# A change to a kernel

A Trainium2 kernel in Tile for eight cores. Each change is traced through the code before it is run; then its result is given, and at the end why.

## The inputs

From the reference program:

~~~python
D_MODEL = 1024
BATCH = 1
SEQ = 256
DEPTH = 2
HEAD_DIM = 64
HEADS_A = 8
HEADS_B = 8
HEADS_C = 8
WIDTH = HEADS_A * HEAD_DIM
N_BRANCH = 3
ROPE_DIM = HEAD_DIM // 4
ROPE_THETA = 500000.0
MOBA_BLOCK = 256
MOBA_TOPK = 3
MOBA_Q_CHUNK = 32
IDX_HEADS = 8
IDX_DIM = 64
DSA_TOPK_MAX = 256
Q_BLOCK = 128
RMS_EPS = 1e-6
SECTION_SIZES = (
    WIDTH, WIDTH, WIDTH, WIDTH,
    WIDTH, WIDTH, WIDTH, WIDTH,
    WIDTH, WIDTH, WIDTH, WIDTH,
    IDX_HEADS * IDX_DIM, IDX_DIM, IDX_HEADS,
    HEADS_C,
    N_BRANCH * D_MODEL,
)
D_IN = sum(SECTION_SIZES)
SPLIT_POINTS = tuple(int(v) for v in np.cumsum(SECTION_SIZES)[:-1])
kernel_name = "hybrid_moba_dsa_fox_gated_trunk"
_drawn_inputs = setup_float32
def setup_float32(seed: int = 0) -> dict:
    key = jax.random.key(0)
    ks = jax.random.split(key, 8)
    x = jax.random.normal(ks[0], (BATCH, SEQ, D_MODEL), jnp.float32)
    norm_gain = 1.0 + 0.05 * jax.random.normal(ks[1], (DEPTH, D_MODEL), jnp.float32)
    w_in = jax.random.normal(ks[2], (DEPTH, D_MODEL, D_IN), jnp.float32) * D_MODEL ** -0.5
    forget_bias = 3.0 + 0.5 * jax.random.normal(ks[3], (DEPTH, HEADS_C), jnp.float32)
    w_branch = jax.random.normal(ks[4], (DEPTH, N_BRANCH, WIDTH, D_MODEL), jnp.float32) * WIDTH ** -0.5
    w_out = jax.random.normal(ks[5], (DEPTH, D_MODEL, D_MODEL), jnp.float32) * (0.5 * D_MODEL ** -0.5)
    final_gain = 1.0 + 0.05 * jax.random.normal(ks[6], (D_MODEL,), jnp.float32)
    return {"x": x, "norm_gain": norm_gain, "w_in": w_in, "forget_bias": forget_bias,
            "w_branch": w_branch, "w_out": w_out, "final_gain": final_gain}
def setup_float32(seed=0):
    import zlib
    import numpy as np
    out = dict(_drawn_inputs(seed))
    spreads = {}
    factors = {'norm_gain': 4.025}
    for name, (base, spread) in spreads.items():
        noise = np.random.default_rng([zlib.crc32(name.encode()), seed]).standard_normal(out[name].shape)
        drawn = base * np.exp(spread * noise) if base else spread * noise
        out[name] = __import__('jax').numpy.asarray(drawn.astype(out[name].dtype))
    for name, factor in factors.items():
        out[name] = (out[name] * factor).astype(out[name].dtype)
    return out
def setup_inputs():
    return {k: jnp.asarray(v).astype(jnp.bfloat16) for k, v in setup_float32(0).items()}
~~~

## The kernel

This version passes the check below. Parts that the changes do not touch are left out, as marked.

~~~python
import math
import numpy as np
import ml_dtypes
import concourse.bass as bass
import concourse.tile as tile
from concourse import mybir
from concourse.masks import make_identity
F32 = mybir.dt.float32
BF = mybir.dt.bfloat16
F16 = mybir.dt.float16
ALU = mybir.AluOpType
ACT = mybir.ActivationFunctionType
AX = mybir.AxisListType
NEG = -1.0e30
MARK = -3.0e38
EPS = 1e-6
def input_shard_spec():
    c8 = ("core_a", "core_b", "hbm")
    return {
        "w_branch": (None, None, None, c8),
        "w_out": (None, None, c8),
        "forget_bias": (None, c8),
        "final_gain": (c8,),
    }
def _tables():
    pos = np.arange(256, dtype=np.float32)
    inv = np.power(np.float32(500000.0), -np.arange(0, 16, 2, dtype=np.float32) / np.float32(16)).astype(np.float32)
    ang = (pos[None, :] * inv[:, None]).astype(np.float32)
    c, s = np.cos(ang).astype(np.float32), np.sin(ang).astype(np.float32)
    C = np.ones((64, 256), np.float32)
    S = np.zeros((64, 256), np.float32)
# ... lines 32 to 35 left out
    eye = np.eye(128, dtype=np.float32)
    le = (i[None, :] <= i[:, None]).astype(np.float32)
    biasq = np.where(le > 0, 0.0, NEG)
    biast = biasq.T
    tri = -1.0 * (i[:, None] <= i[None, :])
    full = -1.0 * np.ones((128, 128))
    perm = np.zeros((128, 128), np.float32)
    perm[[32 * (k // 32) + ((k % 32 + 8) % 16 if k % 32 < 16 else k % 32) for k in range(128)], i] = 1
    bfc = np.concatenate([eye, eye, biasq, biast, tri, full, NEG * eye, perm], 1).astype(np.float32)
    Z = np.zeros((128, 144), np.float32)
# ... lines 46 to 48 left out
    for r in range(8):
        for b, (qo, ko) in enumerate([(128, 0), (128, 128), (0, 0)]):
            for p in range(16):
# ... lines 52 to 54 left out
                cz[r, 32 * b + p, 128:256] = fut
    return rope, bfc, fc, cz
def kernel(tc, ins, outs):
    with tc.manual_schedule():
        _kernel(tc, ins, outs)
def _kernel(tc, ins, outs):
    nc = tc.nc
    out = outs[0]
    V, A, PE, G = nc.vector, nc.scalar, nc.tensor, nc.gpsimd
# ... lines 64 to 72 left out
    RS = 0.125 ** 0.5
    from contextlib import ExitStack
    from itertools import chain
    with ExitStack() as es:
# ... lines 77 to 83 left out
        g16 = cst.tile([8, 128], BF, name="g16")
        nc.scalar.dma_start(out=g16[:], in_=ins["norm_gain"][0].rearrange("(k p) -> k p", p=128))
        eye = cst.tile([128, 128], BF, name="eye")
        make_identity(nc, eye[:])
        xn = sb.tile([128, 2, 1024], BF, name="xn")
        for j in range(2):
            nc.sync.dma_start(out=xn[:, j, :], in_=x_in[128 * j:128 * j + 128, :])
        fc = cst.tile([128, 273], F32, name="fc")
        bfc = cst.tile([128, 8, 128], BF, name="bfc")
        I1, I2 = bfc[:, 0, :], bfc[:, 0:2, :].rearrange("p a b -> p (a b)")
        BQ, BT = bfc[:, 2, :], bfc[:, 3, :]
        TRI = bfc[:, 4, :]
        TRIF = bfc[:, 4:6, :].rearrange("p a b -> p (a b)")
        FUL = bfc[:, 5, :]
        NEGI = bfc[:, 6, :]
        PERM = bfc[:, 7, :]
        I32, ONE1 = fc[:, 0:128], fc[:, 272:273]
        rope = cst.tile([128, 512], F32, name="rope")
# ... lines 102 to 105 left out
        KI, WI, FI, MG = 6656, 6720, 6728, 6736
        WT, WN, WM, WB, WO = [], [], [], [], []
        own = {}
        def weights(l):
            WT.append(wp.tile([128, 8, 4, 128], BF, name=f"wt{l}"))
            WN.append(wp.tile([128, 8, 386], BF, name=f"wn{l}"))
            WM.append(wp.tile([128, 8, 3, 128], BF, name=f"wm{l}"))
            WB.append(wp.tile([128, 3, 4, 128], BF, name=f"wb{l}"))
            WO.append(wp.tile([128, 8, 128], BF, name=f"wo{l}"))
# ... lines 115 to 118 left out
        def load(dst, src, gate=False):
            if gate:
                G.memset(dst if len(dst.shape) == 2 else dst[:, 0], 0.0)
            nc.sync.dma_start(out=dst, in_=src)
        def sect(l, off, n, dyn=True):
            W = w_in[l].rearrange("(k p) c -> p k c", p=128)
            return W[:, :, bass.ds(pid * n + off, n)] if dyn else W[:, :, off:off + n]
        def load_a(l, gate=False):
            load(WT[l][:, :, 0, 0:64], sect(l, offs["qi"], 64), gate)
            if l:
                load(WT[l][:, :, 0, 64:128], sect(l, KI, 64, False))
        def load_c(l, gate=False):
            load(WT[l][:, :, 1, 0:64], sect(l, offs["qC"], 64), gate)
            load(WT[l][:, :, 1, 64:128], sect(l, offs["kC"], 64))
        def load_wf(l):
            with nc.allow_non_contiguous_dma("two columns"):
                load(WN[l][:, :, 192:193], sect(l, WI, 1))
                load(WN[l][:, :, 193:194], sect(l, FI, 1))
        def load_qk(l, t, gate=False):
            for h, c in enumerate("AB"):
                load(WT[l][:, :, 2 + t, 64 * h:64 * h + 64], sect(l, offs["qk"[t] + c], 64), gate and h == 0)
        def load_vg(l, lo, hi, gate=False):
            for n in range(lo, hi):
                c = 64 * n + 2 * (n // 3)
                load(WN[l][:, :, c:c + 64], sect(l, offs["vg"[n // 3] + "ABC"[n % 3]], 64), gate and n == lo)
        def load_m(l, n, gate=False):
            load(WM[l][:, :, n, :], sect(l, MG + 1024 * n, 128), gate)
        def load_b(l, gate=False):
            load(WB[l][:], w_br[l].rearrange("n (p a) c -> p n a c", a=4), gate)
        def load_o(l, gate=False):
            load(WO[l][:], w_o[l].rearrange("(k p) c -> p k c", p=128), gate)
# ... lines 150 to 158 left out
        own["fb"] = cst.tile([128, 2], BF, name="fb")
        with nc.allow_non_contiguous_dma("tiny"):
            load(own["fb"][:], ins["forget_bias"].rearrange("l o -> o l").to_broadcast([128, 2]))
        own["cz"] = cst.tile([80, 256], F32, name="cz")
# ... lines 163 to 166 left out
        def load_small():
            own["xo"] = sb.tile([128, 2, 128], BF, name="xo")
            load(own["xo"][:], x_in[:, bass.ds(pid * 128, 128)].rearrange("(j p) d -> p j d", p=128))
            with nc.allow_non_contiguous_dma("tiny"):
                own["g1"] = cst.tile([128, 1], BF, name="g1")
                load(own["g1"][:], ins["norm_gain"][1:2, bass.ds(pid * 128, 128)].rearrange("o p -> p o"))
                own["fg"] = cst.tile([128, 128], BF, name="fg")
                load(own["fg"][:], ins["final_gain"].rearrange("(o p) -> o p", o=1).to_broadcast([128, 128]))
        D = {}
        shared = []
        def dst(name, shape, dt):
            D[name] = sb.tile(shape, dt, name="d_" + name)
            shared.append(D[name][64:128] if name[:2] == "qi" else D[name][:])
# ... lines 180 to 185 left out
        for j in range(2):
            for n in ("mg0", "ml0", "mg1", "fx"):
                dst(f"{n}{j}", [128, 8, 128], F16)
            D[f"fs{j}"] = sb.tile([128, 9], F32, name=f"d_fs{j}")
# ... lines 190 to 194 left out
        with tc.collective(replica_groups=groups, shared_outs=shared, sems=nsem) as cc:
            sems = dict(zip([*D.keys(), "xh1", "xl1", "oB01", "oB11", "oA11"], cc.sems))
            def send(name, src, half=None, **kw):
                d = D[name][:, 0:8] if name[:2] == "fs" else D[name][:] if half is None else D[name][:, :, 128 * half:128 * half + 128]
                sem = sems[name + "1" if half else name]
                inc = cc.remote_dma_broadcast_einops(d, src, remote_sem=sem, **kw)
                cc.wait_inc(sem, inc, acquire=[d])
            mhalf = cst.tile([128, 2], F32, name="mhalf")
            G.memset(mhalf[:], -0.5)
            thr = cst.tile([80, 1], F32, name="thr")
# ... lines 205 to 207 left out
            hb = cst.tile([48, 64], F32, name="hb")
            G.memset(hb[:], 0.0)
            t16s = {}
            for n in "ABC":
                t16s[n] = cst.tile([128, 2, 128], F16, name="t16" + n)
# ... lines 213 to 216 left out
            for l in range(2):
                VH = sb.tile([128, 2, 3, 65], F16, name=f"VH{l}")
                G.memset(VH[:, :, :, 64:65], 1.0)
                VHs.append(VH)
            I16 = cst.tile([128, 128], F16, name="I16")
            G.tensor_copy(I16[:], eye[:])
            eye2 = cst.tile([128, 128], BF, name="eye2")
            G.tensor_scalar(eye2[:], eye[:], 2.0, None, ALU.mult)
            wz = cst.tile([128, 256], BF, name="wz")
            V.memset(wz[:], 0.0)
            wa = cst.tile([1, 8], F32, name="wa")
            V.memset(wa[:], 0.0)
            A.activation(wa[:], wa[:], ACT.Exp)
            def warm(p, n):
                for _ in range(n):
                    PE.matmul(p[:], wz[:, 128:256], wz[:, 0:p.shape[1]], start=True, stop=True, skip_group_check=True)
            XH = sb.tile([128, 8, 256], BF, name="XH0")
            XL = sb.tile([128, 8, 256], BF, name="XL0")
            ss = sb.tile([128, 2], F32, name="ss0")
            p_a0 = pj.tile([128, 256], F32, name="pj", tag="pj")
            warm(p_a0, 11)
            mm = lambda o, lt, rr, st=False, sp=False: PE.matmul(o, lt, rr, start=st, stop=sp, skip_group_check=True)
            H = [slice(128 * j, 128 * j + 128) for j in range(2)]
            gp = pn.tile([128, 8], BF, name="pn", tag="pn")
            PE.transpose(gp[:], g16[:], eye[0:8, 0:8])
            gTf = cst.tile([128, 8], F32, name="gTf")
            A.activation(gTf[:], gp[:], ACT.Copy)
            junk = tmp.tile([128, 1024], BF, name="junk", bufs=2)
            V.scalar_tensor_tensor(junk[:], xn[:, 0, :], 1.0, xn[:, 0, :], ALU.mult, ALU.mult, accum_out=ss[:, 0:1])
            p_b0 = pj.tile([128, 256], F32, name="pj", tag="pj")
            for k in range(8 + 3):
                if k < 8:
                    pt = pa.tile([128, 256], BF, name="at", tag="at")
# ... lines 250 to 260 left out
            junk = tmp.tile([128, 1024], BF, name="junk", bufs=2)
            A.activation(junk[:], xn[:, 1, :], ACT.Square, accum_out=ss[:, 1:2])
            def norm_r(l, ss_ap):
                ms = sb.tile([128, 2], F32, name=f"ms{l}")
                if l == 1:
                    A.activation(ms[:], ss_ap, ACT.Copy, scale=1.0 / 1024, bias=EPS)
                else:
                    G.tensor_scalar(ms[:], ss_ap, 1.0 / 1024, EPS, ALU.mult, ALU.add)
                r = sb.tile([128, 2], F32, name=f"r{l}")
                G.tensor_tensor(r[:], ms[:], mhalf[:], ALU.pow)
                return r
            def parts(l, r):
                r2 = sb.tile([128, 2, 2], BF, name=f"r2{l}")
                G.tensor_copy(r2[:, 0], r[:])
                G.tensor_tensor(r2[:, 1], r[:], r2[:, 0], ALU.subtract)
                return r2
            fbf = cst.tile([128, 2], F32, name="fbf")
            for l in range(2):
                hp = l == 0
                wt, wn, wm, wb, wo = WT[l], WN[l], WM[l], WB[l], WO[l]
                if l == 1:
                    XH, XL = D["xh"], D["xl"]
                VH = VHs[l]
                def proj_t(t, two, mid=None, p=None, half=8):
                    p = p or pj.tile([128, 256], F32, name="pj", tag="pj")
                    X = (XH, XL) if two else (XH,)
                    w = wt[:, :, t, :] if t < 4 else wm[:, :, t - 4, :]
                    n = 8 * len(X)
                    for i in range(n):
                        if i == half and mid:
                            mid()
                        mm(p[:], w[:, i % 8, :], X[i // 8][:, i % 8, :], i == 0, i == n - 1)
                    return p
                st = {}
                r = None
                sh = tmp.tile([128, 256], F32, name="sh", tag="sh")
                u = tmp.tile([128, 256], F32, name="u", tag="u")
                rb = sb.tile([128, 256], F32, name=f"rb{l}")
                rh = sb.tile([128, 2], F32, name=f"rh{l}")
                rk = sb.tile([80, 128], F32, name=f"rk{l}")
                Cr = sb.tile([128, 256], F32, name=f"Cr{l}")
                Sr = sb.tile([128, 256], F32, name=f"Sr{l}")
                TA = sb.tile([128, 2, 256], F16, name=f"TA{l}")
                TC = sb.tile([64, 2, 2, 256], F16, name=f"TC{l}")
                TQ = sb.tile([128, 2, 256], F16, name=f"TQ{l}")
                TK = sb.tile([128, 2, 256], F16, name=f"TK{l}")
                uc = tmp.tile([64, 2, 256], F32, name="uc", tag="uc", bufs=1)
                wf = sb.tile([128, 2], F32, name=f"wf{l}")
                z = sb.tile([128, 2], F32, name=f"z{l}")
                az = sb.tile([128, 2], F32, name=f"az{l}")
                lf = sb.tile([128, 2], F32, name=f"lf{l}")
                lh = sb.tile([128, 2, 2], F16, name=f"lh{l}")
                rw = sb.tile([128, 2, 256], F32, name=f"rw{l}")
                wk = [sb.tile([80, 128], F32, name=f"wk{l}{i}") for i in range(3)]
                VL = sb.tile([128, 2, 3, 64], F16, name=f"VL{l}") if hp else None
                sg = sb.tile([128, 2, 3, 64], F32, name=f"sg{l}")
                qd, wd = D[f"qi{l}"], D[f"w{l}"]
                cz1 = own["cz"][:, 128:256]
                def spread_r():
                    rbp = pn.tile([128, 256], F32, name="pn", tag="pn")
                    for j in range(2):
                        for h in range(2):
                            mm(rbp[:, H[j]], r2[:, h, j:j + 1].to_broadcast([128, 128]), eye[:], h == j == 0, h == j == 1)
                    return rbp
                def rope_a(p, lo=0):
                    c = slice(lo, lo + p.shape[1])
                    V.stream_shuffle(sh[:, c], p[:], swap)
                    V.tensor_tensor(u[:, c], p[:], rope[:, c], ALU.mult)
                    V.tensor_tensor(sh[:, c], sh[:, c], rope[:, 256 + lo:256 + c.stop], ALU.mult)
                    V.tensor_tensor(TA[:, 0, c], u[:, c], sh[:, c], ALU.add)
                    E = G if c.stop < 256 else V
                    us = tmp.tile([128, 256], F32, name="us", tag="us", bufs=2)
                    E.tensor_tensor(us[:, c], u[:, c], sh[:, c], ALU.add)
                    E.tensor_tensor(TA[:, 1, c], us[:, c], TA[:, 0, c], ALU.subtract)
                    if c.stop < 256:
                        return
                    inc = cc.remote_dma_broadcast_einops(qd[64:128], TA[0:64].rearrange("q h (j s p) -> q h j s p", j=2, s=8),
                                                         remote_sem=sems[f"qi{l}"], rearrange="R q h j S p -> S q h j R p")
                    cc.wait_inc(sems[f"qi{l}"], inc, acquire=[qd[64:128]])
                def tables(rbp):
                    A.activation(rb[:], rbp[:], ACT.Copy, scale=RS)
                    if not hp:
                        G.tensor_copy(rk[:], rb[0:80, 0:128])
                        G.tensor_copy(rk[32:48], rb[32:48, 128:256])
                    else:
                        G.tensor_scalar(rh[:], r[:], 0.5, None, ALU.mult)
                    G.tensor_tensor(Cr[:], rb[:], rope[:, 0:256], ALU.mult)
                    if hp:
# ... lines 349 to 351 left out
                    else:
                        G.tensor_tensor(Sr[:], rb[:], rope[:, 256:512], ALU.mult)
                        G.tensor_scalar(rh[:], r[:], 0.5, None, ALU.mult)
                def qk_c(p):
                    for h in range(2):
                        V.tensor_tensor(uc[:, h, :] if hp else TC[:, 0, h], p[64 * h:64 * h + 64], rb[64 * h:64 * h + 64], ALU.mult)
                    if hp:
                        A.activation(TC[:, 0], uc[:], ACT.Copy)
                def send_w(cols):
                    for j in range(2):
                        if not (hp and j == 0):
                            V.tensor_copy(wf[:, j:j + 1], cols[j][:, 0:1])
                    send(f"w{l}", wf[:], rearrange="R (S p) j -> S (R p) j")
                def forget(cols):
                    if l == 0:
                        V.tensor_copy(fbf[:], own["fb"][:])
                    for j in range(2 if l == 0 else 0):
                        V.tensor_scalar(z[:, j:j + 1], cols[j][:, 1:2], r[:, j:j + 1], fbf[:, l:l + 1], ALU.mult, ALU.add)
                    A.activation(az[:], z[:], ACT.Abs)
                    A.activation(az[:], az[:], ACT.Exp, scale=-1.0)
                    A.activation(az[:], az[:], ACT.Ln, bias=1.0)
                def forget_end():
                    V.scalar_tensor_tensor(lf[:], z[:], 0.0, az[:], ALU.min, ALU.subtract)
                    yield
                    V.tensor_copy(lh[:, 0], lf[:])
                    yield
                    if not hp:
                        return
                    V.tensor_tensor(lh[:, 1], lf[:], lh[:, 0], ALU.subtract)
                    yield
                def roped(p, th):
                    sh = tmp.tile([128, 256], F32, name="shp", tag="shp", bufs=2)
                    pc = tmp.tile([128, 256], F32, name="pc", tag="pc", bufs=2)
                    V.stream_shuffle(sh[:], p[:], swap)
                    A.activation(pc[:], p[:], ACT.Copy)
                    G.tensor_tensor(pc[:], pc[:], Cr[:], ALU.mult)
                    yield
                    V.tensor_tensor(sh[:], sh[:], Sr[:], ALU.mult)
                    G.tensor_tensor(pc[:], pc[:], sh[:], ALU.add)
                    A.activation(th[:, 0, :], pc[:], ACT.Copy)
                    if hp:
                        G.tensor_tensor(th[:, 1, :], pc[:], th[:, 0, :], ALU.subtract)
                    yield
                def roped_pe(p, th):
                    pc = tmp.tile([128, 256], F16, name="pch", tag="pch", bufs=2)
                    A.activation(pc[:], p[:], ACT.Copy)
                    yield
                    rot = pa.tile([128, 256], F32, name="at", tag="at")
                    mm(rot[:], PERM, pc[:], True, True)
                    sh = tmp.tile([128, 256], F32, name="shp", tag="shp", bufs=2)
                    A.activation(sh[:], rot[:], ACT.Copy)
                    G.tensor_tensor(th[:, 1, :], pc[:], Cr[:], ALU.mult)
                    G.tensor_tensor(sh[:], sh[:], Sr[:], ALU.mult)
                    G.tensor_tensor(th[:, 0, :], th[:, 1, :], sh[:], ALU.add)
                    yield
                def idx():
                    for j in (1, 0):
                        n = 128 * (j + 1)
                        p = pa.tile([128, 256], F32, name="at", tag="at")
                        for i, (a, b) in enumerate([(0, 0), (0, 1), (1, 0)]):
                            PE.matmul(p[:, 0:n], qd[:, a, j, :, :].rearrange("q r p -> q (r p)"), TA[:, b, 0:n], start=i == 0, stop=i == 2)
                        V.tensor_scalar(rw[:, j, 0:n], p[:, 0:n], 0.0, wd[:, j:j + 1], ALU.max, ALU.mult)
                def sel():
                    isc = pa.tile([80, 128], F32, name="at", tag="at")
                    mm(isc[:], I1[0:80, 0:80], own["czb"][:], True)
                    for b, (j, ko) in enumerate([(1, 0), (1, 128), (0, 0)]):
                        mm(isc[:], fc[:, 128 + 64 - 32 * b:128 + 144 - 32 * b], rw[:, j, ko:ko + 128], False, b == 2)
                    V.tensor_tensor(wk[0][:], isc[:], rk[:], ALU.mult)
                def natural(p, j, lo, hi, mid=None, at=4):
                    X = (XH, XL) if hp else (XH,)
                    n = 8 * len(X)
                    for i in range(n):
                        if i == at and mid:
                            mid()
                        mm(p[:, 0:hi - lo], X[i // 8][:, i % 8, 128 * j:128 * j + 128], wn[:, i % 8, lo:hi], i == 0, i == n - 1)
                def values(p, j, hi=True, lo=True):
                    pv = p[:, 0:192].rearrange("t (n d) -> t n d", n=3)
                    if hi:
                        A.activation(VH[:, j, :, 0:64], pv, ACT.Copy, scale=r[:, j:j + 1])
                    if hp and lo:
                        V.scalar_tensor_tensor(VL[:, j], pv, r[:, j:j + 1], VH[:, j, :, 0:64], ALU.mult, ALU.subtract)
                def silu(g, j):
                    th = tmp.tile([128, 192], F32, name="thg", tag="thg")
                    gr = tmp.tile([128, 192], F32, name="gr", tag="gr")
                    A.activation(th[:], g, ACT.Tanh, scale=rh[:, j:j + 1])
                    A.activation(gr[:], g, ACT.Copy, scale=rh[:, j:j + 1])
                    if hp or j == 0:
                        G.tensor_scalar(th[:], th[:], 1.0, None, ALU.add)
                    else:
                        return lambda: V.scalar_tensor_tensor(sg[:, j].rearrange("t n d -> t (n d)"), th[:], 1.0, gr[:], ALU.add, ALU.mult)
                    mul = lambda: G.tensor_tensor(sg[:, j].rearrange("t n d -> t (n d)"), th[:], gr[:], ALU.mult)
                    if hp or j == 0:
                        mul()
                    return mul
                m64 = sb.tile([80, 64], F32, name=f"m64{l}")
                plan = {}
                def topk():
                    cur = 0
                    for step in range(15):
                        m8 = m64[:, 8 * (step // 2):8 * (step // 2) + 8]
                        if step % 2 == 0:
                            V.max(out=m8, in_=wk[cur][:])
                        else:
                            nx = 1 if cur != 1 else 2
                            V.match_replace(out=wk[nx][:], in_to_replace=m8, in_values=wk[cur][:], imm_value=MARK)
                            cur = nx
                        next(plan.get(step, iter(())), None)
                        yield
                tk = topk()
                MK = D[f"mk{l}"]
                class Head:
                    def __init__(s, n, Q, K, b):
                        s.n, s.Q, s.K, s.b, s.e, s.h = n, Q, K, b, b + 64, "ABC".index(n)
                        s.rc = None
                    def bias(s):
                        S = s.S = pa.tile([128, 384], F32, name="at", tag="at")
                        mm(S[:, 0:128], I1, BQ, True)
                        mm(S[:, 256:384], I1, BQ)
                        if s.n == "C":
                            for h in range(2 if hp else 1):
                                l0 = lh[:, h, 0:1].to_broadcast([128, 128])
                                l1 = lh[:, h, 1:2].to_broadcast([128, 128])
                                mm(S[:, 0:128], l0, TRI)
                                mm(S[:, 128:384], l0, TRIF)
                                mm(S[:, 256:384], l1, TRI)
                    def scores(s):
                        Q, K, b, e, n = s.Q, s.K, s.b, s.e, s.n
                        pool = (pn, "pn") if hp else (pj, "pj")
                        new = lambda: pool[0].tile([128, 384], F32, name=pool[1], tag=pool[1])
                        S = s.S = new() if n == "B" else s.S
                        parts = [(0, 0), (0, 1), (1, 0)] if hp else [(0, 0)]
                        for a, c in parts if n != "B" else parts[:1]:
                            mm(S[:, 0:128], Q[b:e, c, 0:128], K[b:e, a, 0:128], n == "B" and (a, c) == (0, 0))
                            yield
                            mm(S[:, 128:384], Q[b:e, c, 128:256], K[b:e, a, 0:256])
                            yield
                        if n != "B":
                            return
                        T = s.T = new()
                        st = True
                        for a, c in parts:
                            mm(T[:, 0:256], K[b:e, a, 0:128], Q[b:e, c, 0:256], st)
                            yield
                            mm(T[:, 256:384], K[b:e, a, 128:256], Q[b:e, c, 128:256])
                            yield
                            st = False
                    def mask(s, part=3):
                        S, T = s.S, s.T
                        if part & 1:
                            mm(S[:, 0:128], NEGI, MK[:, 2, :])
                            mm(S[:, 128:384], NEGI, MK[:, 0:2, :].rearrange("q b k -> q (b k)"), False, True)
                        if not part & 2:
                            return
                        mm(T[:, 0:128], MK[:, 2, :], NEGI)
                        mm(T[:, 128:256], MK[:, 0, :], NEGI)
                        mm(T[:, 256:384], MK[:, 1, :], NEGI)
                    def rowmax(s):
                        S = s.S
                        nm = tmp.tile([128, 2], BF, name="nm", tag="nm") if s.n == "B" else tmp.tile([128, 2], F32, name="nmf", tag="nmf")
                        s.nm = nm
                        with nc.allow_low_precision("row max in bf16"):
                            V.tensor_reduce(nm[:, 0:1], S[:, 0:128], AX.X, ALU.max, negate=True)
                            yield
                            V.tensor_reduce(nm[:, 1:2], S[:, 128:384], AX.X, ALU.max, negate=True)
                            yield
                    def rowmax_pieces(s):
                        s.nm = tmp.tile([128, 2], F32, name="nmf", tag="nmf")
                        pm = tmp.tile([128, 6], F32, name="pm", tag="pm", bufs=1)
                        for i in range(6):
                            V.tensor_reduce(pm[:, i:i + 1], s.S[:, 64 * i:64 * i + 64], AX.X, ALU.max)
                            yield
                        V.tensor_reduce(s.nm[:, 0:1], pm[:, 0:2], AX.X, ALU.max, negate=True)
                        V.tensor_reduce(s.nm[:, 1:2], pm[:, 2:6], AX.X, ALU.max, negate=True)
                        yield
                    def expo(s):
                        nm = s.nm
                        s.P = tmp.tile([128, 384], F16, name="P", tag="P")
                        if s.n != "B":
                            s.N = tmp.tile([128, 384], F16, name="N", tag="N")
                            A.activation(s.N[:, 0:128], s.S[:, 0:128], ACT.Exp, bias=nm[:, 0:1])
                            A.activation(s.N[:, 128:384], s.S[:, 128:384], ACT.Exp, bias=nm[:, 1:2])
                            return
                        T = s.T
                        mm(T[:, 0:128], nm[:, 0:1].to_broadcast([128, 128]), I1)
                        mm(T[:, 128:384], nm[:, 1:2].to_broadcast([128, 128]), I2, False, True)
                        A.activation(s.P[:], T[:], ACT.Exp)
                    def turn_pe(s):
                        s.pt = pa.tile([128, 384], F16, name="at", tag="at")
                        for i in range(3):
                            PE.transpose(s.pt[:, 128 * i:128 * i + 128], s.N[:, 128 * i:128 * i + 128], I16[:])
                    def turn_act(s):
                        A.activation(s.P[:], s.pt[:], ACT.Copy)
                    def turn(s):
                        s.turn_pe()
                        s.turn_act()
                    def pv(s, norm=True):
                        O = s.O = pa.tile([128, 2, 65], F32, name="at", tag="at")
                        P, head = s.P, s.h
                        prs = [(0, 0, 0), (1, 1, 0), (1, 2, 1)]
                        for i, (j, blk, ch) in enumerate(prs):
                            mm(O[:, j, :], P[:, 128 * blk:128 * blk + 128], VH[:, ch, head, :], i == 0, not hp and i == 2)
                        if hp:
                            for i, (j, blk, ch) in enumerate(prs):
                                mm(O[:, j, 0:64], P[:, 128 * blk:128 * blk + 128], VL[:, ch, head, :], False, i == 2)
                        if norm:
                            s.norm()
                    def recip(s):
                        if s.rc is None:
                            s.rc = tmp.tile([128, 2], F32, name="rc", tag="rc")
                            V.reciprocal(s.rc[:], s.O[:, :, 64])
                    def norm(s, halves=(0, 1)):
                        O, head = s.O, s.h
                        w = 128 if hp else 64
                        if 0 in halves:
                            s.recip()
                            s.t16 = tmp.tile([128, 2, w], F16, name="t16", tag="t16") if hp else t16s[s.n]
                        rc, t16 = s.rc, s.t16
                        if 0 in halves:
                            s.t32 = tmp.tile([128, 2, 64], F32, name="t32", tag="t32") if hp else s.t16
                        tgt = s.t32
                        for j in halves:
                            V.scalar_tensor_tensor(tgt[:, j, 0:64].rearrange("t (a p) -> t p a", a=4), O[:, j, 0:64].rearrange("t (p a) -> t p a", a=4), rc[:, j:j + 1],
                                                   sg[:, j, head, :].rearrange("t (p a) -> t p a", a=4), ALU.mult, ALU.mult)
                        if hp:
                            if s.n == "B":
# ... lines 577 to 584 left out
                    def lo(s):
                        V.tensor_tensor(s.t16[:, :, 64:128], s.t32[:], s.t16[:, :, 0:64], ALU.subtract)
                    def out(s):
                        w = 128 if hp else 64
                        if s.n == "B" or not hp and s.n == "A":
                            for j in range(2):
                                pt = pa.tile([128, 128], F16, name="at", tag="at")
                                PE.transpose(pt[:], s.t16[:, j, :], I16[:])
                                ot = tmp.tile([128, 128], F16, name="oth", tag="oth", bufs=4)
                                A.activation(ot[0:w], pt[0:w], ACT.Copy)
                                send(f"o{s.n}{l}", ot[0:w], half=j, repeat="R (j p) f -> S (R p) j f", sizes=dict(j=w // 16))
                            return
                        pt = pa.tile([128, 256], F16, name="at", tag="at")
                        for j in range(2):
                            PE.transpose(pt[:, 128 * j:128 * j + 128], s.t16[:, j, :], I16[:])
                        ot = tmp.tile([w, 256], F16, name="ot", tag="ot")
                        A.activation(ot[:], pt[0:w], ACT.Copy)
                        send(f"o{s.n}{l}", ot[:], repeat="R (j p) f -> S (R p) j f", sizes=dict(j=w // 16))
                HA, HB, HC = Head("A", TQ, TK, 0), Head("B", TQ, TK, 64), Head("C", TC[:, :, 0, :], TC[:, :, 1, :], 0)
                def now(g):
                    for _ in g:
                        pass
                def run(*heads):
                    heads = list(heads)
                    while heads:
                        for h in list(heads):
                            if next(h, True):
                                heads.remove(h)
                gated = {}
                def branch(n, merge=True):
                    d = D[f"o{n}{l}"]
                    y = pn.tile([128, 256], F32, name="pn", tag="pn") if hp else pj.tile([128, 256], F32, name="pj", tag="pj")
                    nk = 8 if hp else 4
                    for k in range(nk):
                        mm(y[:], wb[:, "ABC".index(n), k % 4, :], d[:, k, :], k == 0, k == nk - 1)
                    if not merge:
                        return y
                    g = tmp.tile([128, 256], F32, name="gy", tag="gy")
                    V.scalar_tensor_tensor(g[:], gated[n][:], 1.0, y[:], ALU.add, ALU.mult)
                    return g
                def gate(n, mid=None, raw=True):
                    p = proj_t(4 + "ABC".index(n), hp, mid)
                    if raw:
                        gate_raw(n, p)
                    return p
                def gate_raw(n, p):
                    raw = tmp.tile([128, 256], F32, name="raw", tag="raw")
                    if n == "B" or not hp:
                        V.tensor_tensor(raw[:], p[:], rb[:], ALU.mult)
                    else:
                        A.activation(raw[:], p[:], ACT.Copy)
                        G.tensor_tensor(raw[:], raw[:], rb[:], ALU.mult)
                    gated[n] = raw
                def gtanh(n):
                    A.activation(gated[n][:], gated[n][:], ACT.Tanh, scale=0.5 / RS)
                left = [(n, i) for n in ("ACB" if hp else "CBA") for i in range(16 if hp else 8)]
                gp = {}
                def pump(m):
                    for _ in range(m):
                        n, i = left.pop(0)
                        if i == 0:
                            gp[n] = pj.tile([128, 256], F32, name="pj", tag="pj") if hp or n == "A" else pn.tile([128, 256], F32, name="pn", tag="pn")
                        mm(gp[n][:], wm[:, i % 8, "ABC".index(n), :], (XH, XL)[i // 8][:, i % 8, :], i == 0, i == (15 if hp else 7))
                def gates_seen():
                    seen = tmp.tile([128, 2], F32, name="seen", tag="seen")
                    nj = 2 if hp else 1
                    V.tensor_copy(seen[:, 0:nj], sg[:, 0:nj, 0, 0])
                    yield
                if hp:
# ... lines 654 to 666 left out
                    pnat = [pn.tile([128, 194], F32, name="pn", tag="pn") for _ in range(2)]
                    cols = [p[:, 192:194] for p in pnat]
                    natural(pnat[0], 0, 0, 194)
                    values(pnat[0], 0, lo=False)
                    next(gT1)
                    natural(pnat[1], 1, 0, 194)
                    V.tensor_copy(wf[:, 0:1], cols[0][:, 0:1])
                    values(pnat[0], 0, hi=False)
                    send_w(cols)
                    load_m(0, 1, True)
                    load_b(0)
                    own["czb"] = cst.tile([80, 128], BF, name="czb")
# ... lines 679 to 684 left out
                    load_vg(1, 0, 1)
                    values(pnat[1], 1, lo=False)
                    forget(cols)
                    idx()
                    values(pnat[1], 1, hi=False)
                    next(gT2)
                    pg = [pj.tile([128, 192], F32, name="pj", tag="pj") for _ in range(2)]
                    natural(pg[0], 0, 194, 386)
                    sel()
                    natural(pg[1], 1, 194, 386)
                    silu(pg[0][:], 0)
                    silu(pg[1][:], 1)
                    fe = forget_end()
                    plan.update({0: fe, 1: fe, 2: fe})
                    for _ in range(3):
                        next(tk)
# ... lines 701 to 703 left out
                    mc, ma = HC.rowmax(), HA.rowmax()
                    plan.update({7: mc, 8: mc, 10: ma, 11: ma})
                    for _ in range(6):
                        next(tk)
# ... lines 708 to 710 left out
                    for _ in range(3):
                        next(tk)
                    plan[13] = gates_seen()
                    HA.expo()
                    pump(5)
# ... lines 716 to 718 left out
                    pump(4)
                    HA.pv(False)
                else:
                    pw = pn.tile([128, 2, 2], F32, name="pn", tag="pn")
                    cols = [pw[:, j, :] for j in range(2)]
                    p_a = [pj.tile([128, 128], F32, name="pj", tag="pj") for _ in range(2)]
                    warm(p_a[0], 4)
                    def narrow(j):
                        for i in range(16):
                            mm(pw[:, j, :], (XH, XL)[i // 8][:, i % 8, H[j]], wn[:, i % 8, 192:194], i == 0 and j == 0, i == 15)
                    tail_sum(0)
                    for j in range(2):
                        for i in range(16):
                            mm(p_a[j][:], wt[:, i % 8, 0, :], (XH, XL)[i // 8][:, i % 8, H[j]], i == 0, i == 15)
                        if j == 0:
                            tail_sum(1)
                            rope_a(p_a[0])
                    sp = pn.tile([128, 2], F32, name="pn", tag="pn")
                    for j in range(2):
                        PE.matmul(sp[:, j:j + 1], D["ss"][:, 128 * j:128 * j + 128], ONE1[0:8], start=True, stop=True)
                    r = norm_r(1, sp[:])
                    narrow(0)
                    narrow(1)
                    pt = pa.tile([128, 256], F32, name="at", tag="at")
                    for j in range(2):
                        PE.transpose(pt[:, H[j]], xo[:, H[j]], I32)
                    xt = sb.tile([128, 2, 256], BF, name="xt")
                    A.activation(xt[:, 0], pt[:], ACT.Copy)
                    rope_a(p_a[1], 128)
                    r2 = parts(1, r)
                    send_w(cols)
                    V.tensor_tensor(xt[:, 1], pt[:], xt[:, 0], ALU.subtract)
                    fgh = cst.tile([128, 128], F32, name="fgh")
                    V.tensor_scalar(fgh[:], own["fg"][:], 0.5, None, ALU.mult)
                    load_vg(1, 3, 6, True)
                    for n in (0, 2, 1):
                        load_m(1, n)
                    load_b(1)
                    def mid():
                        tables(spread_r())
                        for j in range(2):
                            A.activation(z[:, j:j + 1], cols[j][:, 1:2], ACT.Identity, scale=r[:, j:j + 1], bias=fbf[:, 1:2])
                        idx()
                    p_b = proj_t(1, False, mid=mid, half=5)
                    qk_c(p_b)
                    forget(cols)
                    p_1 = proj_t(2, False, mid=sel, half=1)
                    gT1 = roped_pe(p_1, TQ)
                    next(gT1)
                    p_2 = proj_t(3, False, mid=lambda: next(gT1), half=4)
                    fe = forget_end()
                    plan.update({1: fe, 2: fe})
                    for _ in range(5):
                        next(tk)
                    gT2 = roped_pe(p_2, TK)
                    next(gT2)
                    pnat = [pn.tile([128, 386], F32, name="pn", tag="pn") for _ in range(2)]
                    HA.bias()
                    HC.bias()
                    run(HC.scores())
                    now(gT2)
                    A.activation(wa[:], wa[:], ACT.Tanh)
                    natural(pnat[0], 0, 0, 386)
                    values(pnat[0], 0)
                    silu(pnat[0][:, 194:386], 0)
                    mx = HC.rowmax_pieces()
                    plan.update({i: mx for i in range(7, 14)})
                    for _ in range(9):
                        next(tk)
                    HC.expo()
                    natural(pnat[1], 1, 0, 386, lambda: run(HB.scores(), HA.scores()), 5)
                    values(pnat[1], 1)
                    silu_mul = silu(pnat[1][:, 194:386], 1)
                    HC.turn()
                    pump(4)
                for _ in tk:
                    pass
                V.tensor_tensor(hb[0:16], m64[0:16], m64[32:48, ::-1], ALU.max)
                V.tensor_tensor(hb[32:48], m64[0:16], m64[32:48, ::-1], ALU.max)
                V.tensor_copy(thr[64:80], m64[64:80, 63:64])
                V.tensor_reduce(thr[0:48], hb[:], AX.X, ALU.min)
                if l == 0:
                    HC.recip()
                    G.tensor_copy(WT[1][0:80, 0, 2, 0:1], thr[:])
                    load_qk(1, 0)
                mk = sb.tile([80, 128], BF, name=f"mk{l}")
                V.scalar_tensor_tensor(mk[:], wk[0][:], thr[:], cz1, ALU.is_lt, ALU.max)
                for b in range(3):
                    inc = cc.remote_dma_broadcast_einops(MK[:, b, :], mk[32 * b:32 * b + 16, :], remote_sem=sems[f"mk{l}"], repeat="R p f -> S (R p) f")
                cc.wait_inc(sems[f"mk{l}"], 3 * inc, acquire=[MK[:]])
                if l == 1:
                    load_o(1, True)
                if hp:
                    HC.norm()
                    HA.recip()
                    HC.lo()
                    HA.norm()
                    pump(4)
                    HB.mask(1)
                    HC.out()
                    gate_raw("A", gp["A"])
                    HB.mask(2)
                    now(HB.rowmax())
                    pump(3)
                    HB.expo()
                    HA.out()
                    pump(5)
                    gate_raw("C", gp["C"])
                    HB.pv()
                    pump(10)
                    HB.out()
                    load_qk(1, 1, True)
                    pump(4)
                    gate_raw("B", gp["B"])
                    gtanh("C")
                    gtanh("A")
                    gtanh("B")
                else:
                    now(HA.rowmax())
                    HA.expo()
                    now(gates_seen())
                    HB.mask()
                    now(HB.rowmax())
                    silu_mul()
                    pump(3)
                    HC.pv()
                    pump(2)
                    HB.expo()
                    HA.turn_pe()
                    pump(3)
                    HA.turn_act()
                    HC.out()
                    HB.pv()
                    HA.pv()
                    pump(3)
                    HB.out()
                    pump(2)
                    HA.out()
                    gate_raw("C", gp["C"])
                    gtanh("C")
                    pump(1)
                    gate_raw("B", gp["B"])
                    gtanh("B")
                    pump(6)
                    gate_raw("A", gp["A"])
                    gtanh("A")
                nk = 8 if hp else 4
                def half(n, j):
                    y = pa.tile([128, 128], F32, name="at", tag="at")
                    for k in range(nk):
                        mm(y[:], wb[:, "ABC".index(n), k % 4, :], D[f"o{n}{l}"][:, k, H[j]], k == 0, k == nk - 1)
                    return y
                g1, g2, m16, s32 = [], [], [], []
                def scaled(n, y, j):
                    g = tmp.tile([128, 128], F32, name="gy" + n, tag="gy" + n)
                    V.scalar_tensor_tensor(g[:], gated[n][:, H[j]], 1.0, y[:], ALU.add, ALU.mult)
                    return g
                def merged(j):
                    m16.append(sb.tile([128, 2 if hp else 1, 128], F16, name=f"m16{l}{j}"))
                    V.tensor_tensor(m16[j][:, 0, :], gc[j], g2[j][:], ALU.add)
                    send(f"mg{l}{j}", m16[j][:, 0, :], repeat="R p f -> S p R f")
                def lows(j):
                    V.tensor_tensor(m16[j][:, 1, :], s32[j][:], m16[j][:, 0, :], ALU.subtract)
                    send(f"ml{l}{j}", m16[j][:, 1, :], repeat="R p f -> S p R f")
                def sums(j):
                    s32.append(tmp.tile([128, 128], F32, name="s32", tag="s32"))
                    V.tensor_tensor(s32[j][:], gc[j], g2[j][:], ALU.add)
                gc, ys = [], []
                order = "CAB" if hp else "CBA"
                add1 = lambda j, E=V: E.tensor_tensor(gc[j], gc[j], g1[j][:], ALU.add)
                if hp:
                    for j in range(2):
                        ys.append([half(n, j) for n in order])
                        gc.append(scaled("C", ys[j][0], j)[:])
                        if j == 1:
                            lows(0)
                        g1.append(scaled("A", ys[j][1], j))
                        add1(j)
                        g2.append(scaled("B", ys[j][2], j))
                        merged(j)
                        sums(j)
                    lows(1)
                else:
                    C0, B0, C1 = half("C", 0), half("B", 0), half("C", 1)
                    gc.append(scaled("C", C0, 0)[:])
# ... lines 904 to 913 left out
                if hp:
                    g1f = cst.tile([128, 1], F32, name="g1f")
                    V.tensor_scalar(g1f[:], own["g1"][:], 0.5, None, ALU.mult)
                    s1 = sb.tile([1, 256], F32, name="s1")
                nh = 2 if hp else 1
                y = [pa.tile([128, 128], F32, name="at", tag="at") for _ in range(2)]
# ... lines 920 to 930 left out
                sq = [sb.tile([128, 128], F32, name=f"sq{l}{j}") for j in range(2)]
                xs = [sb.tile([128, 3 - nh, 128] if l else [128, 2, 128], F16, name=f"xs{l}{j}") for j in range(2)]
                for j in range(2):
# ... lines 934 to 939 left out
                    else:
                        s2 = sb.tile([128, 1], F32, name=f"s2{j}")
# ... lines 942 to 945 left out
                if hp:
                    xo = sb.tile([128, 256], F32, name="xo1")
                    for j in range(2):
                        A.activation(xo[:, H[j]], y[j][:], ACT.Copy, scale=0.5)
                def tail_sum(j, sq=sq):
                    sp = pn.tile([1, 128], F32, name="pn", tag="pn")
                    PE.matmul(sp[:], ONE1, sq[j][:], start=True, stop=True)
                    A.activation(s1[:, H[j]], sp[:], ACT.Copy)
                    if j == 1:
                        send("ss", s1[:], repeat="R p f -> S (R p) f")
                        load_vg(1, 1, 3, True)
        res = sb.tile([128, 2, 1024], BF, name="res")
        rv = res[:].rearrange("p j (r e) -> p j r e", r=8)
        ov = out[0].rearrange("(j p) d -> p j d", p=128)
        rf = [sb.tile([128, 1], F32, name=f"rf{j}") for j in range(2)]
        for j in range(2):
            V.tensor_reduce(rf[j][:], D[f"fs{j}"][:], AX.X, ALU.add)
            G.tensor_tensor(rf[j][:], rf[j][:], mhalf[:, 0:1], ALU.pow)
        for j in range(2):
# ... lines 965 to 973 left out
~~~

## The check

Each version is built for the chip and then run in the instruction-level simulator with its race detector on. The run must end, and the outputs must be finite and agree with the reference within bounds. A version can fail by a data race, a semaphore race, a deadlock, NaN or inf, wrong values, a read of memory that it has not written, or a refusal by the build. The simulator fills memory that was never written with NaN and refuses most reads of bytes that still belong to an earlier tile. Tile gives a tile its slot at its first write; tiles of one tag take their slots in the order in which the code first writes them, while other ready work may be reordered; a deadlock over slots is found when the kernel is built.

## Change 1, to the kernel above

~~~diff
--- before.py
+++ after.py
@@ -435,14 +435,10 @@
                     gr = tmp.tile([128, 192], F32, name="gr", tag="gr")
                     A.activation(th[:], g, ACT.Tanh, scale=rh[:, j:j + 1])
                     A.activation(gr[:], g, ACT.Copy, scale=rh[:, j:j + 1])
-                    if hp or j == 0:
-                        G.tensor_scalar(th[:], th[:], 1.0, None, ALU.add)
-                    else:
+                    if not hp:
                         return lambda: V.scalar_tensor_tensor(sg[:, j].rearrange("t n d -> t (n d)"), th[:], 1.0, gr[:], ALU.add, ALU.mult)
-                    mul = lambda: G.tensor_tensor(sg[:, j].rearrange("t n d -> t (n d)"), th[:], gr[:], ALU.mult)
-                    if hp or j == 0:
-                        mul()
-                    return mul
+                    G.tensor_scalar(th[:], th[:], 1.0, None, ALU.add)
+                    G.tensor_tensor(sg[:, j].rearrange("t n d -> t (n d)"), th[:], gr[:], ALU.mult)
                 m64 = sb.tile([80, 64], F32, name=f"m64{l}")
                 plan = {}
                 def topk():
@@ -780,9 +776,9 @@
                     A.activation(wa[:], wa[:], ACT.Tanh)
                     natural(pnat[0], 0, 0, 386)
                     values(pnat[0], 0)
-                    silu(pnat[0][:, 194:386], 0)
+                    silu_mul0 = silu(pnat[0][:, 194:386], 0)
                     mx = HC.rowmax_pieces()
-                    plan.update({i: mx for i in range(7, 14)})
+                    plan.update({i: mx for i in range(8, 15)})
                     for _ in range(9):
                         next(tk)
                     HC.expo()
@@ -836,7 +832,7 @@
                 else:
                     now(HA.rowmax())
                     HA.expo()
-                    now(gates_seen())
+                    silu_mul0()
                     HB.mask()
                     now(HB.rowmax())
                     silu_mul()
~~~

### Trace

**Step 1. The diff, hunk by hunk.**
- Hunk 1, `silu`: in layer 1 both `j` now return a lambda doing one `V.scalar_tensor_tensor` into `sg[:, j]`. Layer 0 keeps the two G operations, now inline. Touches `th` (tag `thg`), `gr` (tag `gr`) and `sg`.
- Hunk 2, layer 1 schedule: the lambda for `j == 0` is kept as `silu_mul0`. The pieces generator `mx` moves from plan keys 7..13 to 8..14. Touches `pm`, the `nmf` tile and the step at which each is written.
- Hunk 3, layer 1 tail: `now(gates_seen())` goes and `silu_mul0()` takes its place. Touches `sg[:, 0]` and the layer 1 use of tag `seen`.

**Step 2. Hunk 1, layer 0.** Is `hp` behaviour unchanged? With `hp` true, `if not hp:` is skipped. `G.tensor_scalar(th...)` adds 1.0 and `G.tensor_tensor(sg...)` multiplies by `gr`, the same two operations as before. The old return value was ignored by `silu(pg[0][:], 0)` and `silu(pg[1][:], 1)`, so returning None is harmless.

**Step 3. Hunk 1, layer 1 operands.** For `j == 0` the new V instruction has `th` [128,192] F32 and `gr` [128,192] F32 as inputs and `sg[:, 0]` viewed as [128,192] as output. All three are tiles of 128 partitions, `th` and `gr` written by A from the PSUM slice. Neither tensor input is in PSUM. The value is `(th + 1.0) * gr`, which equals the old add followed by multiply. The closure binds this call's own `th`, `gr` and `j`, so the later call for `j == 1` does not alter it.

**Step 4. Lifetimes of `thg` and `gr`.** Could holding `th` of `j == 0` until `silu_mul0()` block the `th` of `j == 1`? The default buffer count of `tmp` is in left-out lines. Taking the tightest case of one slot, A would stall at the second Tanh until V reaches `silu_mul0`. V before that point still has top-k steps, the threshold work, `mk` and `HA.rowmax()`. These need PE scores and values that A produced before the second `silu`; HA's scores are issued inside `natural(pnat[1], ...)`, ahead of that Tanh. No cycle appears among these printed lines, with one thing left to settle: the V operation at plan key 14, taken up in steps 6 and 7.

**Step 5. Hunk 3.** Who writes `sg[:, 0]` before `norm` reads it? `silu_mul0()` is traced before `HC.pv()`, whose `s.norm()` reads `sg[:, j, head, :]`. `sg[:, 1]` comes from `silu_mul()`, also traced earlier. Both writers and the reader are V, and Tile orders the data dependence. `gates_seen` in layer 1 only copied `sg[:, 0:1, 0, 0]` into `seen`, which nothing else reads. Its removal drops a V wait on G, and G no longer writes `sg` in layer 1. This place closes.

**Step 6. Hunk 2: counting the generator.** `topk` runs `for step in range(15)`, so steps are 0..14. Each `next(tk)` executes one step, then `next(plan.get(step, iter(())), None)`, then yields.
- First group in layer 1: `for _ in range(5): next(tk)` gives steps 0, 1, 2, 3, 4.
- Second group: `for _ in range(9): next(tk)` gives steps 5 to 13. The line is unchanged by the diff.
- Step 14 runs only in `for _ in tk: pass`, which stands after `HC.expo()`, `natural(pnat[1], ...)`, `HC.turn()` and `pump(4)`.

No line is left out of this branch between the two groups and `HC.expo()`, so no hidden `next(tk)` can intervene.

`rowmax_pieces` yields seven times. Advances 1 to 6 each issue one `V.tensor_reduce(pm[:, i:i + 1], ...)`. Advance 7 issues the two reductions into `s.nm[:, 0:1]` and `s.nm[:, 1:2]`. The Python tile `s.nm` is made at advance 1, but that is only the `tile()` call.

Old keys: step 7 gives i = 0, step 10 gives i = 3, step 12 gives i = 5, step 13 gives advance 7. Both `nm` columns were written before `HC.expo()`.

New keys: step 8 gives i = 0, step 11 gives i = 3, step 13 gives i = 5. Advance 7 is at step 14. At `HC.expo()`, six columns of `pm` are written and `nm` has no writer.

**Step 7. What `HC.expo()` then reads.** For n == "C" it takes `nm = s.nm` and issues `A.activation(s.N[:, 0:128], s.S[:, 0:128], ACT.Exp, bias=nm[:, 0:1])` and the same with `nm[:, 1:2]`. Could Tile's dependency tracking defer them behind the later reductions? Dependencies follow the order in which the code issues instructions. The reductions come later, so they form a write after read, placing them behind the activations rather than ahead. Could an earlier layer's value stand in? Layer 0's HC and HA made their own `nmf` tiles in `rowmax`; this tile is new and no line writes it earlier. A tile receives its slot at its first write, so at this read the tile has no written bytes of its own: the location is either never written or still another tile's. The Exp bias is therefore a read of undefined data, on every schedule.

**Step 8. Remaining consequences.** Were the read let through with NaN filling, `s.N` would become NaN, then `HC.turn()`, `HC.pv()` and the output after it. Were old bytes used, the row maximum would be wrong, though a shift alone would cancel between numerator and denominator unless it overflowed. Both come after the unwritten read itself. The late reductions also still read `pm`, which stays alive until then; that is secondary.

**Step 9. Weighing.** The move of the SiLU product to V and the loss of `gates_seen` close. The shifted plan does not: nine advances end at step 13, while the write of `nm` now waits for step 14, after its reader. This is certain and independent of timing. The forecast is a refusal at the Exp in layer 1's `HC.expo()`, for reading a bias tile that nothing has written. A slot deadlock at the build over that same tile, or NaN propagation, is a less likely form of the same fault.

Verdict before the run: it reads memory that it has not written, or goes out of bounds (chance of passing: 2 in 100).

### Result

The version read memory that it had not written, or went out of bounds.

~~~text
concourse.bass_interp.WorkerFailure: Worker process crashed during simulation: 1 (exit code 1), 2 (exit code 1), 3 (exit code 1), 4 (exit code 1), 5 (exit code 1), 6 (exit code 1), 7 (exit code 1), 8 (exit code 1)
Worker 1 raised RuntimeError: Attempt to read data for sbuf tensor nmf_1227 (id: 186) accessed memory that's uninitialized
(The other workers' errors are in this exception's `raised`, and on stderr.)
~~~

## Trying a fix

Steps 6 and 7 of the trace found this fault. The tile in the message, `nmf_1227`, is the `name="nmf"` tile that `rowmax_pieces` makes; with keys 8 to 14 its seventh advance lies at step 14, while nine calls after the first five stop at step 13, before `HC.expo()` reads it.

~~~diff
--- before.py
+++ after.py
@@ -780,5 +780,5 @@
                     mx = HC.rowmax_pieces()
                     plan.update({i: mx for i in range(8, 15)})
-                    for _ in range(9):
+                    for _ in range(10):
                         next(tk)
                     HC.expo()
~~~

Five and ten advances run steps 0 to 14, so both `nmf` columns are written before `HC.expo()`. Step 14 still yields, so the tenth `next(tk)` does not raise, and the later loop only ends the generator. No V instruction is printed between old steps 13 and 14, so V's order stays. The remaining risk is the `thg` and `gr` tiles held until `silu_mul0()`, whose default slot count is left out; no cycle over them is seen. Chance of passing: 92 in 100.

The patched version passed the check.

The run confirms that all fifteen steps may be issued before `HC.expo()` and that nothing else in change 1 fails this check; the patched version was not run on a chip. The patch cures the fault: both `nmf` columns have a writer issued ahead of Exp. It keeps keys 8 to 14, but step 14 is now issued before `HC.expo()`. The slots of `thg` and `gr`, left out above, gave no deadlock in the patched version; hunks 1 and 3 were not tested alone.

## Why change 1 failed

The rule that decides this comes from the code and the message: each byte an activation reads as its bias needs a writer issued earlier. In the version before the change, keys 7 to 13 placed the seventh advance at step 13, inside the nine.

A chip would be harmed as well (not run): Exp would take whatever bytes lie there as its bias. A common shift cancels in the normalisation only if `s.N`, which is F16, neither overflows nor underflows.

The trace in hindsight. The forecast was right. Steps 6 and 7 decided it, and both hold. Step 4 rested on a left-out buffer count for `tmp` and assumed one slot.

On step 7's doubt between never-written bytes and another tile's, the message says only that the memory is uninitialized. The result rules out step 9's less likely forms, since the build finished and the read was refused before any NaN check.

The patched version keeps `silu_mul0` and has no `gates_seen()` in layer 1, which agrees with what steps 2 to 5 found harmless.

To carry over. When the keys of a plan driven by a step generator are moved, count the advances made before the consumer is issued and check that every advance that writes what the consumer reads, here the last one, falls within them.
